# A change to a kernel

A Trainium2 kernel in raw Bass. Each change is traced through the code before it is run; then its result is given, and at the end why.

## The inputs

From the reference program:

~~~python
D_MODEL = 2048
BATCH = 1
SEQ = 512
DEPTH = 2
DEC_BATCH = 1
DEC_SEQ = 32
PAST_LEN = 256
CHUNK = 64
QBLOCK = 128
HEAD_DIM = 128
GROUP_W = D_MODEL // 4
H_FOX = GROUP_W // HEAD_DIM
H_BAND = GROUP_W // HEAD_DIM
H_SWA_Q = GROUP_W // HEAD_DIM
H_SWA_KV = H_SWA_Q // 2
H_MEM = 4
MEM_HD = GROUP_W // H_MEM
N_MEM = 256
BAND_PREV = 8
BAND_CTX = BAND_PREV * CHUNK
SWA_WINDOW = 128
SWA_PREV = SWA_WINDOW // CHUNK
REL_CLIP = 128
ROPE_THETA = 10000.0
LN_EPS = 1e-5
FORGET_BIAS_INIT = 3.0
NEG_INF = -1e30
ALPHA = (2 * DEPTH) ** 0.25
BETA = (8 * DEPTH) ** -0.25
FOX_W = H_FOX * HEAD_DIM
BAND_W = H_BAND * HEAD_DIM
SWA_Q_W = H_SWA_Q * HEAD_DIM
SWA_KV_W = H_SWA_KV * HEAD_DIM
MEM_W = H_MEM * MEM_HD
IN_SIZES = (FOX_W, FOX_W, FOX_W, H_FOX, BAND_W, BAND_W, BAND_W, SWA_Q_W, SWA_KV_W, SWA_KV_W, MEM_W, D_MODEL)
IN_TOTAL = sum(IN_SIZES)
kernel_name = 'hybrid_streaming_encoder_step'
~~~

The reference program's inputs, by name, type and shape:

~~~text
x_prompt: float32 [1, 512, 2048]
x_sample: float32 [1, 32, 2048]
cache_fox_k: float32 [2, 1, 256, 4, 128]
cache_fox_v: float32 [2, 1, 256, 4, 128]
cache_fox_logf: float32 [2, 1, 256, 4]
cache_band_k: float32 [2, 1, 256, 4, 128]
cache_band_v: float32 [2, 1, 256, 4, 128]
cache_swa_k: float32 [2, 1, 128, 2, 128]
cache_swa_v: float32 [2, 1, 128, 2, 128]
cache_mem_k: float32 [2, 1, 256, 4, 128]
cache_mem_v: float32 [2, 1, 256, 4, 128]
mem_prompt: float32 [1, 256, 2048]
ln_in_g: float32 [2048]
ln_in_b: float32 [2048]
w_in: float32 [2, 2048, 6660]
b_f: float32 [2, 4]
rel_bias: float32 [2, 4, 257]
sinks: float32 [2, 4]
w_mem_kv: float32 [2, 2048, 1024]
w_out: float32 [2, 2048, 2048]
ln_g: float32 [2, 2048]
ln_b: float32 [2, 2048]
~~~

## The kernel

This version passes the check below. Parts that the changes do not touch are left out, as marked.

~~~python
from contextlib import ExitStack
from itertools import count
import concourse.bass as bass
from concourse import mybir
ALU = mybir.AluOpType
ACT = mybir.ActivationFunctionType
F32 = mybir.dt.float32
F32R = mybir.dt.float32r
AX_X = mybir.AxisListType.X
P = 128
DM = 2048
KC = DM // P
SEQ, DEC, PAST = 512, 32, 256
TOK = SEQ + DEC
HALF = TOK // 2
DEPTH = 2
# ... lines 17 to 25 left out
TILES = [(i * P, P) for i in range(SEQ // P)] + [(SEQ, DEC)]
NT = len(TILES)
MEM_TILES = 2 * GH
HEAD_TILES = 4
# ... lines 30 to 33 left out
O_ROWS = P_ROWS + PAIR_TILES * PAIRS
WT = O_ROWS + KC
FIRST_TILES = MEM_TILES + HEAD_TILES
C0 = FIRST_TILES
LAST_ROWS = P_ROWS + PAIR_TILES * PAIRS - 2
O0 = C0 + 2
LT = O0 + 2 * KC
KS = KC // 2
UPPER, LOWER = slice(0, KS), slice(KS, KC)
# ... lines 43 to 54 left out
class Group:
    def __init__(self, blocks, cached, own, place, sink=False):
        self.blocks, self.cached, self.own, self.place, self.sink = blocks, cached, own, place, sink
        self.width = [P * len(b) for b in blocks] + [P * cached + own]
        self.at = [sum(w + 1 for w in self.width[:i]) for i in range(NT)]
# ... lines 60 to 62 left out
BAND = Group(CAUSAL, 2, DEC, [(1, 0, 2), (1, 384, 0), (2, 0, 1), (0, 0, 3), (3, 0, 4)])
SWA = Group([[0], [0, 1], [1, 2], [2, 3]], 1, DEC, [(0, 0, 1), (0, 256, 2), (1, 0, 3), (1, 256, 0), (2, 0, 4)], sink=True)
MEM = Group([[0, 1]] * 4, 2, 0, [(0, 0, 0), (0, 256, 1), (1, 0, 2), (1, 256, 3), (2, 0, 4)])
SW = sum(w + 1 for w in FOX.width)
PTW = 10 * P + 3 * DEC
PE_PLAN = [
    [("mem", 0), ("mem", 1), ("mem", 2), ("mem", 3), ("mem", 4), ("mem", 5), ("mv", 4), ("mem", 6), ("mv", 5),
# ... lines 70 to 89 stand in the diff
     ("w", 6), ("mv", 6), ("w", 7), ("mv", 7), ("tokens", 0)]]
NG = 8
GC = KC // NG
NQ = 4
GATE_STEP, GATE_LOW = 9, 32
def own(eng, *values):
    out = []
# ... lines 97 to 109 left out
def made(p, name):
    return len(BLOCKS) * p + BLOCKS.index(name) + 1
def summed_up(p, name):
    return len(WEIGHT_SUMS) * p + WEIGHT_SUMS.index(name) + 1
def token_sum(l, name):
    return len(TOKEN_SUMS) * l + TOKEN_SUMS.index(name) + 1
def ran(p, name):
    return len(PRODUCTS) * p + PRODUCTS.index(name) + 1
def taken(p, name):
    return len(TAKEN) * p + TAKEN.index(name) + 1
# ... lines 120 to 126 left out
        self.eng, self.sem, self.base, self.k = eng, sem, 0, 0
# ... lines 128 to 137 left out
def encoder_step(nc, wt, wff, bff, x_t, mem_t, fox_k, fox_v, fox_logf, band_k, band_v, swa_k, swa_v, mem_k, mem_v,
                 rel_pad, sinks, ln_gt, ln_bt, ident_d, causal_d, swa_mask_d, cos_d, sin_d,
                 y_o, fk_o, fv_o, fl_o, bk_o, bv_o, sk_o, sv_o, mk_o, mv_o):
    with ExitStack() as ctx:
        top = [nc.sbuf_base]
        top[0] += -top[0] % 64
        def sb_at(name, shape, off, dt=F32):
            return nc.alloc_sbuf_tensor_at(name, shape, dt, offset=off)
        def sb(name, shape, dt=F32):
            size = 4
            for s in shape[1:]:
                size *= s
            off = top[0]
            top[0] += size + -size % 64
            return sb_at(name, shape, off, dt)
        def sem(name):
            return ctx.enter_context(nc.semaphore(name))
# ... lines 155 to 167 stand in the diff
        LNB = sb("LNB", [P, 5, TOK])
        ones = sb("ones", [P, P])
        arena = top[0]
        MTH = sb("MTH", [P, KC, NMEM], F32R)
        MTR = sb_at("MTR", [P, KC, NMEM], top[0])
        MTL = sb("MTL", [P, KC, NMEM], F32R)
        arena_end, top[0] = top[0], arena
# ... lines 175 to 181 left out
        V = sb("V", [P, NT, HD])
        PT = sb_at("PT", [P, PTW], top[0])
        S = sb("S", [P, SW])
        KTC = sb("KTC", [P, PAST])
        VC = sb("VC", [P, 2, HD])
        sin = sb_at("sin", [P, TOK], top[0])
        BI = sb("BI", [P, SEQ + PAST + DEC])
        BD = sb("BD", [P, TOK])
        OS = sb_at("OS", [P, TOK], top[0])
        cos = sb("cos", [P, TOK])
        assert top[0] <= arena_end, (top[0], arena_end)
        top[0] = arena_end
        MT = sb_at("MT", [P, 2, NMEM], top[0])
        MVN = sb_at("MVN", [P, 2, NMEM], top[0] + 8 * NMEM)
        XR = sb_at("XR", [P, 2, TOK], top[0])
        CL = sb_at("CL", [GH, PAST], top[0] + 16 * NMEM)
        top[0] += 16 * NMEM + 4 * PAST
        ident = sb("ident", [P, P])
# ... lines 200 to 202 left out
        gT = sb("gT", [P, (DEPTH + 1) * KC])
        bT = sb("bT", [P, (DEPTH + 1) * KC])
# ... lines 205 to 211 left out
        XST = sb("XST", [P, 6, NT])
        assert top[0] <= nc.sbuf_usable_end, (top[0], nc.sbuf_usable_end)
        SPL = sb_at("SPL", [P, 5, TOK], lnb_at, F32R)
# ... lines 215 to 220 left out
        spent = [t.rearrange("p c t -> p (c t)")[:, DM * i:DM * (i + 1)] for t in (OY[:, :, :], XH[:, :, :])
                 for i in range(4)]
        o_rest = nc.dram_tensor("o_rest", (SPILLED, P, TOK), F32, kind="Internal").ap()
        nc_rows = nc.dram_tensor("nc_rows", (GH, SEQ + PAST + DEC), F32, kind="Internal").ap()
        rel_rows = nc.dram_tensor("rel_rows", (DEPTH * GH, P, RELW), F32, kind="Internal").ap()
# ... lines 226 to 229 left out
        s_x = [sem(f"s_x{i}") for i in range(NT)]
        raw = [sem("raw0"), sem("raw1")]
# ... lines 232 to 242 left out
        o_x = sem("o_x")
        o_fl = sem("o_fl")
        o_rows = sem("o_rows")
        o_y = sem("o_y")
        hi = sem("hi")
        lo = sem("lo")
# ... lines 249 to 254 stand in the diff
        x_sd = sem("x_sd")
        x_norm = sem("x_norm")
        x_turn = sem("x_turn")
        x_smp = sem("x_smp")
        x_smph = sem("x_smph")
        c_dx = sem("c_dx")
# ... lines 261 to 277 left out
        nx = sem("nx")
        to = sem("to")
        tf = sem("tf")
        xh = sem("xh")
# ... lines 282 to 346 left out
        N_TURN = 3
        def z2(slot):
            return GB[:, 2 * slot:2 * slot + 2, 0:HALF]
        def split2(t):
            return t.rearrange("p (h c) -> p h c", h=2)
        def half(h):
# ... lines 353 to 359 stand in the diff
        WHB, WLB = (t.rearrange("p s k m -> p (s k) m") for t in (WH[:, :, :, :], WL[:, :, :, :]))
        BACK = OY[:, UPPER, half(1)]
        def slot(p, name):
            i, at = p % SW_PAIRS, BLOCKS.index(name)
            if i == SW_PAIRS - 1 and name == "a22":
                at = BLOCKS.index("s1")
            return (len(BLOCKS) * i + at) % SLOTS
        def weight_block(p, name):
            at = slice(KS * slot(p, name), KS * (slot(p, name) + 1))
            return WHB[:, at, :], WLB[:, at, :]
        def weight_source(name):
            s, rows = {"a11": (0, UPPER), "s1": (0, UPPER), "a12": (0, LOWER), "s4": (0, LOWER), "a21": (1, UPPER),
                       "s3": (1, UPPER), "s2": (1, UPPER), "a22": (1, LOWER)}[name]
            return WR[:, s, rows, :]
        def x_piece(name):
            rows, h = {"t3": (UPPER, 1), "t2": (UPPER, 0), "t1": (LOWER, 1), "t4": (LOWER, 0)}[name]
            hi_part = {"t3": TX[:, 0, :, :], "t2": TX[:, 1, :, :], "t1": XH[:, UPPER, half(1)],
                       "t4": XL[:, UPPER, half(1)]}[name]
            return OY[:, rows, half(h)], hi_part, TLOW[:, rows, half(h)]
# ... lines 379 to 391 left out
        def _(sp):
            sp.dma_start(WR[:, 0, :, :], wt[0]).then_inc(raw[0], 16)
            for p in range(NQ):
                cs = slice(p * KC // NQ, (p + 1) * KC // NQ)
                sp.dma_start(MTR[:, cs, :], mem_t[:, cs, :]).then_inc(ld_mem[p], 16)
            def load_rows(i):
                t0, r = TILES[i]
                sp.dma_start(token_rows(i), x_t[t0:t0 + r, :]).then_inc(s_x[i], 16)
# ... lines 400 to 415 stand in the diff
            sp.dma_start(bF[:, :], bff).then_inc(s_const, 16)
            sp.dma_start(WFR[:, :, :], wff).then_inc(s_const, 16)
            sp.dma_start(CL[:, :], fox_logf[:, 0:PAST]).then_inc(s_const, 16)
            def load_weights(first, last, tile, row):
                with sp.Fori(first, last) as m:
                    nc.cur_bb.disable_value_cache()
                    for s in range(2):
                        sp.wait_ge(lo, m * 2 + (tile + s - 1))
                        sp.dma_start(WR[:, s, :, :], wt[m * 2 + (row + s)]).then_inc(raw[s], 16)
            def load_pair(l, i):
                p, row = l * SW_PAIRS + i, l * WT + H_ROWS + 2 * (i + 2)
                def load(s, rows, done):
                    sp.dma_start(WR[:, s, rows, :], wt[row + s][:, rows, :]).then_inc(done[s], 16)
                if i == 0:
                    sp.wait_ge(lo, l * LT + FIRST_TILES - 1)
                    load(0, UPPER, raw_u)
                    sp.wait_ge(lo, l * LT + FIRST_TILES)
                    load(1, UPPER, raw_u)
                    load(1, LOWER, raw_l)
                    load(0, LOWER, raw_l)
                    return
                sp.wait_ge(b_lo, made(p - 1, "s1"))
                load(0, UPPER, raw_u)
                sp.wait_ge(w_sum, summed_up(p - 1, "s4"))
                load(1, UPPER, raw_u)
                sp.wait_ge(b_lo, made(p - 1, "s4"))
                load(0, LOWER, raw_l)
# ... lines 443 to 449 stand in the diff
                    sp.wait_ge(b_lo, made((l + 1) * SW_PAIRS - 1, name))
                    sp.dma_start(WR[:, s, :, :], wt[l * WT + LAST_ROWS + s]).then_inc(raw[s], 16)
                for h in range(2):
                    load_weights(0, KC // 2, l * LT + O0 + h * KC, l * WT + O_ROWS)
            for g in range(NG):
                cs = slice(g * GC, (g + 1) * GC)
                sp.wait_ge(nx, KC * rounds(DEPTH, 1) + (g + 1) * GC)
                sp.dma_start(y_o[cs, :, half(1)].rearrange("c p t -> p c t"), OY[:, cs, half(1)]).then_inc(o_x, 16)
            sp.wait_ge(o_x, 16 * NG * (2 * DEPTH + 1))
        @block.tensor
        def _(pe):
            def gemm_half(n, s, hf, free, hooks={}):
# ... lines 462 to 464 left out
                for i, (w, x) in enumerate(((WH, XH), (WL, XH), (WH, XL))):
# ... lines 466 to 476 left out
            def first_out_tiles(n, m, l, middle, between, mean):
# ... lines 478 to 486 left out
                passes = list(enumerate(((WH, XH), (WL, XH), (WH, XL))))
# ... lines 488 to 600 left out
            def two_tiles(l, p, after={}):
# ... lines 602 to 612 left out
                if first:
                    pe.wait_ge(zf[0], l * (LT // 2) + C0 // 2 + 1)
# ... lines 615 to 619 left out
                if first:
                    pe.wait_ge(zf[1], l * (LT // 2) + C0 // 2 + 1)
# ... lines 622 to 722 left out
            def last_statistics():
# ... lines 724 to 729 left out
                pe.matmul(AB[:, 1, 0:HALF], ones[:, :], OY[:, KC - 1, half(1)], start=False, stop=True)
# ... lines 731 to 733 left out
            def forget(l, hs, middle):
                pe.wait_ge(ffl, l + 1)
                rnd = rounds(l, hs[-1] if l else 0)
                pe.wait_ge(xh, KC * (rnd + 1))
                if l == 0:
                    pe.wait_ge(nx, KC)
                    pe.wait_ge(x_smph, 1)
                for h in hs:
                    for k in range(KC):
                        mm = pe.matmul(AB[0:GATE_LOW + GH, h, 0:HALF], gate_chunk(k), XH[:, k, half(h)],
# ... lines 744 to 746 left out
                for k in range(KC):
                    pe.wait_ge(xl, NG * rnd + k // GC + 1)
                    for h in hs:
                        mm = pe.matmul(AB[0:GATE_LOW + GH, h, 0:HALF], gate_chunk(k), XL[:, k, half(h)],
# ... lines 751 to 753 left out
            def turn_mem(l, i):
                f = i - GH
                pe.wait_ge(tf, l * GH + max(f, 1))
                pe.wait_ge(zf[i % 2], l * (LT // 2) + i // 2 + 2)
                if f == 0:
                    pe.wait_ge(s_const, 16 * N_CONST)
                for c in range(2):
                    mm = pe.transpose(GB[:, 1 + 2 * (f % 2), P * c:P * (c + 1)],
                                      MT[:, i % 2, P * c:P * (c + 1)], ident[:, :])
                mm.then_inc(to, 1)
            def turn_x(c):
                if c == 0:
                    pe.wait_ge(s_turn, 16 * N_TURN)
                    pe.wait_ge(x_norm, NT)
                    for k in range(KC):
                        mm = pe.transpose(AB[:, 3, DEC * k:DEC * (k + 1)], XTS[0:DEC, P * k:P * (k + 1)],
                                          ident[0:DEC, 0:DEC])
                    mm.then_inc(x_turn, 1)
# ... lines 772 to 778 stand in the diff
                pe.wait_ge(hi, n + 1)
                pe.wait_ge(zf[s], l * (LT // 2) + j // 2 + 1)
                for i, (w, x) in enumerate(((WH, MTH), (WL, MTH), (WH, MTL))):
                    if i == 1:
                        pe.wait_ge(lo, n + 1)
                    for k in range(KC):
# ... lines 785 to 795 left out
            for l in range(DEPTH):
# ... lines 797 to 800 left out
                for kind, i in PE_PLAN[l]:
                    if kind == "mem":
                        mem_tile(l, i, TURNED.get(i, {}) if l == 0 else {}, last_sums if l and i == 0 else None)
                    elif kind == "forget":
# ... lines 805 to 808 left out
                for s in range(2):
                    pe.wait_ge(zf[s], l * (LT // 2) + MEM_TILES // 2 + 1)
# ... lines 811 to 815 left out
                for h in range(2):
                    n, m = l * LT + O0 + h * KC, l * (LT // 2) + (O0 + h * KC) // 2 + 1
                    def first_sums():
                        statistics(l + 1, [0])
                    def first_mean():
                        pe.wait_ge(zf[0], m + 1)
                        mean_of_first([half(h)], [h])
# ... lines 823 to 835 left out
        def _(act):
            chain = Chain(act, c_al)
            def w_hi(n, s, m):
                act.wait_ge(raw[s], 16 * m)
                act.copy(WH[:, s, :, :], WR[:, s, :, :]).then_inc(hi, 1)
# ... lines 841 to 844 left out
            def exps(g, u, places=range(NT)):
                if g is MEM:
                    act.wait_ge(mk, 5 * u + 5)
                    act.wait_ge(pv, 2 * u + 2)
                    for b, col, i in g.place:
                        r, w = TILES[i][1], g.width[i]
                        act.activation(S[0:r, g.at[i]:g.at[i] + w], AB[0:r, b, col:col + w], ACT.Exp,
                                       bias=nmx[0:r, i:i + 1], accum_out=esum[0:r, i:i + 1]).then_inc(ex, 1)
                    return
                for j in places:
# ... lines 855 to 858 left out
                    act.activation(s, s, ACT.Exp, bias=nmx[0:r, i:i + 1],
                                   accum_out=esum[0:r, i:i + 1]).then_inc(ex, 1)
            def scale_probs(g, u):
                act.wait_ge(inv_sum, u + 1)
                for i in g.order:
                    r, w = TILES[i][1], g.width[i]
                    s = S[0:r, g.at[i]:g.at[i] + w]
                    act.activation(s, s, ACT.Identity, scale=rsum[0:r, i:i + 1]).then_inc(pr, 1)
            def take_probs(g, u, vu):
                n = sum(len(b) for b in g.blocks)
                for b in range(2):
                    act.wait_ge(pt, 3 * u + b + 1)
                    act.copy(PT[:, 512 * b:512 * (b + 1)], AB[:, b, :]).then_inc(pte, 1)
# ... lines 872 to 874 left out
                act.copy(PT[0:DEC, 10 * P + 2 * DEC:PTW], AB[0:DEC, 2, 320:320 + DEC]).then_inc(pte, 1)
                act.copy(V[0:DEC, 4, :], AB[0:DEC, 2, 352:352 + P]).then_inc(vse, 1)
            def take_v(vu):
                act.wait_ge(vt, vu + 1)
                act.copy(V[:, 0:4, :], AB[:, 3, :].rearrange("p (b d) -> p b d", b=4)).then_inc(ve, 1)
            def take_o(u, c):
                act.wait_ge(pv, 2 * u + 3)
                act.copy(OY[:, c, 0:SEQ], AB[:, 3, :]).then_inc(oe, 1)
                act.wait_ge(pv, 2 * u + 4)
                act.copy(OY[:, c, SEQ:TOK], AB[:, 2, 0:DEC]).then_inc(oe, 1)
            def gate_exp(s, u):
                act.wait_ge(gd, u + 1)
                act.activation(split2(ES[:, :]), z2(s), ACT.Tanh, scale=0.5).then_inc(eg, 1)
            def last_gate_exp(h):
                act.activation(ES[:, half(h)], GB[:, 2 + h, 0:HALF], ACT.Tanh, scale=0.5).then_inc(egl, 1)
            def o_hi(c, h):
                act.copy(XH[:, c, half(h)], OY[:, c, half(h)]).then_inc(oh[h], 1)
            def k_hi(kl, w, cached):
                act.copy(KH[:, 0:w], KT[:, 0:w])
                act.wait_ge(ld_kc, 16 * (kl + 1))
                act.copy(KCH[:, 0:P * cached], KTC[:, 0:P * cached]).then_inc(kh, 1)
            def block_hi(p, name):
                i, at, l = p % SW_PAIRS, BLOCKS.index(name), p // SW_PAIRS
                if i == 0 and at < SLOTS:
                    act.wait_ge(zd, l * LT + MEM_TILES + (4 if at < 2 else 5))
# ... lines 900 to 907 left out
                act.copy(weight_block(p, name)[0], weight_source(name)).then_inc(b_hi, 1)
            def copy_product(p):
# ... lines 910 to 912 left out
                act.copy(CU[:, :], bank("p1")).then_inc(c_copy, 1)
            def x_sum_hi(l, name):
                act.wait_ge(x_sums, token_sum(l, name))
                source, hi_part, _ = x_piece(name)
                act.copy(hi_part, source).then_inc(x_thi, 1)
            def first_head(l, u, vu, kl):
# ... lines 919 to 921 left out
                act.copy(split2(KT[:, :]), z2(0)).then_inc(zf[0], 1)
# ... lines 923 to 928 left out
                act.copy(KCH, KTC[:, :]).then_inc(kh, 1)
# ... lines 930 to 937 left out
                act.copy(split2(VT[:, :]), z2(0)).then_inc(zf[0], 1)
# ... lines 939 to 943 left out
                act.copy(split2(GA[:, :]), z2(1)).then_inc(zf[1], 1)
# ... lines 945 to 948 left out
            def take_head(i, u, l):
# ... lines 950 to 953 left out
                act.copy(dst[:, 0:SEQ], AB[:, 3, :]).then_inc(oe, 1)
                act.wait_ge(pv, 2 * u + 4)
                act.copy(dst[:, SEQ:TOK], AB[:, 2, 0:DEC]).then_inc(oe, 1)
            def gate_tanh(u):
                act.wait_ge(gd, u + 1)
                act.activation(ES[:, :], GA[:, :], ACT.Tanh, scale=0.5).then_inc(eg, 1)
            def after_head(i, l, a):
# ... lines 961 to 966 left out
                else:
                    act.wait_ge(zf[1], l * (LT // 2) + MEM_TILES // 2 + 3)
# ... lines 969 to 978 left out
            def head(g, l, i, u, vu, kl):
# ... lines 980 to 983 left out
                act.copy(KCH, KTC[:, :]).then_inc(kh, 1)
# ... lines 985 to 997 left out
            def swap_halves(src, r):
# ... lines 999 to 1002 left out
                act.copy(QT[h:HD, :], src[0:h, :]).then_inc(swapped, 1)
            def take_late(u, l, at):
                act.wait_ge(pv, 2 * u + 3)
                act.wait_ge(o_head, 16 * (l * SPILLED + 2 * GH + at))
                act.copy(BD[:, 0:SEQ], AB[:, 3, :]).then_inc(oe, 1)
                act.wait_ge(pv, 2 * u + 4)
                act.copy(BD[:, SEQ:TOK], AB[:, 2, 0:DEC]).then_inc(oe, 1)
# ... lines 1010 to 1094 left out
            def last_head(l, u, kl, dm, at, d):
# ... lines 1096 to 1102 left out
                act.copy(XH[:, UPPER, half(1)], BACK).then_inc(back_hi, 1)
# ... lines 1104 to 1126 left out
                w_hi(n + 3, 1, m + 1)
# ... lines 1128 to 1135 left out
            def mem_hi(r):
                for p in range(NQ):
                    cs = slice(p * KC // NQ, (p + 1) * KC // NQ)
                    act.wait_ge(ld_mem[p], 16 * (r + 1))
                    act.copy(MTH[:, cs, :], MTR[:, cs, :]).then_inc(m_hi, 1)
# ... lines 1141 to 1143 left out
            def square(rnd, c, s, cols):
                act.wait_ge(cen, c + (rnd * KC + 1))
                act.wait_ge(sm2, c + (rnd * KC + 1))
                act.activation(SQ[s][:, cols], OY[:, c, cols], ACT.Square).then_inc(sqr, 1)
            def seed(r, h):
# ... lines 1149 to 1153 left out
                act.activation(RSTD[:, cols], SCR[:, cols], ACT.Exp, scale=-0.5).then_inc(sd, 1)
            def x_chunk(r, h, c, split=True):
                rnd, cols, at, g = rounds(r, h), half(h), r * KC + c, c // GC
                act.wait_ge(n2, NG * sums(r, h) + g + 1)
                act.activation(OY[:, c, cols], OY[:, c, cols], ACT.Identity, bias=bT[:, at:at + 1],
                               scale=gT[:, at:at + 1]).then_inc(nx, 1)
                if split or (c % GC == GC - 1 and not (r == DEPTH and h == 1)):
                    act.wait_ge(nx, rnd * KC + c + 1)
                if split:
                    act.copy(XH[:, c, cols], OY[:, c, cols]).then_inc(xh, 1)
                if c % GC == GC - 1 and not (r == DEPTH and h == 1):
                    cs = slice(g * GC, (g + 1) * GC)
                    act.dma_start(y_o[cs, :, cols].rearrange("c p t -> p c t"), OY[:, cs, cols]).then_inc(o_x, 16)
            def gate_weights(l):
                act.copy(gate_part(0), WFR[:, l * KC:(l + 1) * KC, :]).then_inc(ffh, 1)
# ... lines 1169 to 1181 stand in the diff
            def first_sum(i):
# ... lines 1183 to 1189 stand in the diff
                act.activation(spent[3 + i][0:r, :], token_rows(i), ACT.Square, bias=XST[0:r, 1, i:i + 1],
                               accum_out=XST[0:r, 2, i:i + 1]).then_inc(x_sq, 1)
            def first_seed():
                act.wait_ge(x_ve, 1)
                act.activation(XST[:, 4, :], XST[:, 3, :], ACT.Ln).then_inc(c_ax, 1)
                act.wait_ge(c_ax, 1)
                act.activation(XST[:, 4, :], XST[:, 4, :], ACT.Exp, scale=-0.5).then_inc(x_sd, 1)
# ... lines 1197 to 1206 stand in the diff
            mem_hi(0)
            act.wait_ge(s_one, 1)
            act.preload_act_table_set("natural_log_exp_and_others")
            for l in range(DEPTH):
                for kind, i in ACT_PLAN[l]:
                    if kind == "w1":
                        w_hi(1, 1, 1)
                    elif kind == "sum":
                        first_sum(i)
                    elif kind == "square":
                        first_square(i)
                    elif kind == "sample":
                        act.wait_ge(s_const, 16 * N_CONST)
                        gate_weights(0)
                        first_sample()
                    elif kind == "seed" and l == 0:
                        first_seed()
# ... lines 1224 to 1230 stand in the diff
                    elif kind == "late":
                        for c in range(KC - 3, KC):
                            x_chunk(l, 0, c)
                    else:
                        mem_done(l, i)
                x_sum_hi(l, "t3")
                x_sum_hi(l, "t2")
                act.wait_ge(ffa, l + 1)
                chain.link(act.activation(T1, T1, ACT.Exp, scale=-1.0))
                act.preload_act_table_set("natural_log")
                act.activation(T1, T1, ACT.Ln, bias=1.0).then_inc(ffe, 1)
# ... lines 1242 to 1248 left out
                for h in range(2):
                    n, m = l * LT + O0 + h * KC, l * (LT // 2) + (O0 + h * KC) // 2 + 1
                    rnd = sums(r, h)
                    if h == 1:
                        seed(r, 0)
                    for c in range(KC):
                        if h == 1 and c == KC - 1:
                            square(rnd, c, c % 2, half(h))
                            if r < DEPTH:
                                act.wait_ge(zd, n + c + 2)
                                w_hi(n + c + 2, 1, m + c // 2 + 1)
# ... lines 1260 to 1266 left out
                        square(rnd, c, c % 2, half(h))
# ... lines 1268 to 1293 left out
        def _(dve):
            chain = Chain(dve, c_da)
            def w_lo(n, s):
                dve.wait_ge(hi, n + 1)
                dve.tensor_tensor(WL[:, s, :, :], WR[:, s, :, :], WH[:, s, :, :].bitcast(F32),
                                  ALU.subtract).then_inc(lo, 1)
            def soft_in(g, u, l=None, j=None, k=0, places=range(NT)):
# ... lines 1301 to 1306 left out
                for place in places:
# ... lines 1308 to 1312 left out
                    def add(c0, c1, bias, ):
# ... lines 1314 to 1341 left out
            def invert_sums(u):
                dve.wait_ge(ex, 5 * u + 5)
                dve.reciprocal(rsum[:, 0:NT], esum[:, 0:NT]).then_inc(inv_sum, 1)
# ... lines 1345 to 1367 left out
            def rope(dst, r):
# ... lines 1369 to 1371 left out
                dve.tensor_tensor(dst[:, :], dst[:, :], QT[:, :], ALU.add).then_inc(roped, 1)
            def rope_query(src, r, u):
# ... lines 1374 to 1377 left out
                dve.tensor_tensor(QL, src[:, :], QH.bitcast(F32), ALU.subtract).then_inc(late_q, 1)
# ... lines 1379 to 1382 left out
            def k_lo(kl, w, cached):
                dve.wait_ge(kh, kl + 1)
                dve.tensor_tensor(KL[:, 0:w], KT[:, 0:w], KH[:, 0:w].bitcast(F32), ALU.subtract)
                dve.tensor_tensor(KCL[:, 0:P * cached], KTC[:, 0:P * cached], KCH[:, 0:P * cached].bitcast(F32),
                                  ALU.subtract).then_inc(k_low, 1)
# ... lines 1388 to 1409 left out
            def block_lo(p, name):
                hi_part, lo_part = weight_block(p, name)
                dve.wait_ge(b_hi, made(p, name))
                dve.tensor_tensor(lo_part, weight_source(name), hi_part.bitcast(F32), ALU.subtract).then_inc(b_lo, 1)
            def take_product(p, name, dst=None):
# ... lines 1415 to 1423 left out
                dve.tensor_tensor(out, bank(product), other, ALU.add).then_inc(c_out, 1)
            def token_sums(l, names):
                dve.wait_ge(o_x, 16 * NG * (2 * l + 1))
                dve.wait_ge(xl, NG * (2 * l + 1))
# ... lines 1428 to 1440 left out
            def x_sum_low(l, name):
# ... lines 1442 to 1444 left out
                dve.tensor_tensor(lo_part, source, hi_part.bitcast(F32), ALU.subtract).then_inc(x_tlo, 1)
# ... lines 1446 to 1526 left out
            def last_gated(h, l):
                at = half(h)
                dve.wait_ge(oe, 2 * HEADS * (l + 1) + 2)
                dve.scalar_tensor_tensor(OY[:, KC - 1, at], OY[:, KC - 1, at], 0.5, GA[:, at], ALU.mult,
                                         ALU.mult).then_inc(gdl, 1)
# ... lines 1532 to 1535 left out
            def o_lo(c, h, l):
                dve.wait_ge(oh[h], c + (l * KC + 1))
                dve.tensor_tensor(XL[:, c, half(h)], OY[:, c, half(h)], XH[:, c, half(h)].bitcast(F32),
                                  ALU.subtract).then_inc(ol[h], 1)
            def gate_early(u):
                dve.wait_ge(eg, u + 1)
                dve.scalar_tensor_tensor(ES[:, :], ES[:, :], 1.0, GA[:, :], ALU.add, ALU.mult).then_inc(early, 1)
            def gate_late(u, out):
                dve.wait_ge(early, u - u // HEADS * (HEADS - SPILLED) + 1)
                dve.wait_ge(oe, 2 * u + 4)
                dve.scalar_tensor_tensor(out[:, :], out[:, :], 0.5, ES[:, :], ALU.mult, ALU.mult).then_inc(gd, 1)
# ... lines 1547 to 1702 left out
            def centre(c, cols):
                dve.tensor_tensor(OY[:, c, cols], OY[:, c, cols], SHIFT[:, cols], ALU.subtract).then_inc(cen, 1)
            def add_up(rnd, c, cols):
                dve.wait_ge(cen, c + (rnd * KC + 1))
                dve.wait_ge(sm1, c + (rnd * KC + 1))
                dve.tensor_tensor(SUM1[:, cols], SUM1[:, cols], OY[:, c, cols], ALU.add).then_inc(sm1, 1)
            def add_squares(rnd, c, s, cols):
                dve.wait_ge(sqr, c + (rnd * KC + 1))
                dve.wait_ge(sm2, c + (rnd * KC + 2))
                dve.tensor_tensor(SUM2[:, cols], SUM2[:, cols], SQ[s][:, cols], ALU.add).then_inc(sm2, 1)
            def rstd(r, h):
                rnd, cols = sums(r, h), half(h)
                mean, mean_sq = AB[:, h, 0:HALF], AB[:, 2 + h, 0:HALF]
                ve, scr, nmr, inv = VE[:, cols], SCR[:, cols], NMR[:, cols], RSTD[:, cols]
                dve.wait_ge(m2, rnd + 1)
                dve.scalar_tensor_tensor(ve, mean_sq, EPS, scr, ALU.add, ALU.subtract).then_inc(vr, 1)
# ... lines 1719 to 1722 left out
                dve.scalar_tensor_tensor(nmr, mean, -1.0, inv, ALU.mult, ALU.mult).then_inc(bs, 1)
# ... lines 1724 to 1726 left out
            def normalise(r, h, g):
                rnd, cols, cs = sums(r, h), half(h), slice(g * GC, (g + 1) * GC)
                dve.tensor_tensor(OY[:, cs, cols], OY[:, cs, cols], across(RSTD, cols), ALU.mult).then_inc(n1, 1)
                dve.wait_ge(n1, NG * rnd + g + 1)
                if g == 0:
                    dve.wait_ge(bs, rnd + 1)
                dve.tensor_tensor(OY[:, cs, cols], OY[:, cs, cols], across(NMR, cols), ALU.add).then_inc(n2, 1)
            def last_normalise():
                rnd, cols = sums(DEPTH, 1), half(1)
                mean, mean_sq = AB[:, 1, 0:HALF], AB[:, 3, 0:HALF]
                ve, scr, inv = VE[:, cols], SCR[:, cols], RSTD[:, cols]
                def every_chunk(t):
                    return t.unsqueeze(1).broadcast_to([P, GC, HALF])
                def less_mean(g):
                    y = OY[:, g * GC:(g + 1) * GC, cols]
                    dve.tensor_tensor(y, y, every_chunk(mean), ALU.subtract).then_inc(n1, 1)
                def scaled(g):
                    y = OY[:, g * GC:(g + 1) * GC, cols]
                    dve.wait_ge(n1, NG * rnd + g + 1)
                    dve.tensor_tensor(y, y, every_chunk(inv), ALU.mult).then_inc(n2, 1)
                dve.wait_ge(m2, rnd + 1)
                dve.scalar_tensor_tensor(ve, mean_sq, EPS, scr, ALU.add, ALU.subtract).then_inc(vr, 1)
# ... lines 1749 to 1751 left out
                chain.step(dve.scalar_tensor_tensor(scr, inv, -0.5, ve, ALU.mult, ALU.mult))
                less_mean(2)
                chain.wait()
                chain.step(dve.tensor_tensor(scr, scr, inv, ALU.mult))
                less_mean(3)
                chain.wait()
                chain.step(dve.scalar_tensor_tensor(inv, scr, 1.5, inv, ALU.add, ALU.mult))
                less_mean(4)
                chain.wait()
                for g in range(NG):
# ... lines 1762 to 1764 left out
            def x_lo(r, h, g):
                rnd, cols, cs = rounds(r, h), half(h) if r else slice(0, SEQ), slice(g * GC, (g + 1) * GC)
                dve.wait_ge(xh, rnd * KC + (g + 1) * GC)
                dve.tensor_tensor(XL[:, cs, cols], OY[:, cs, cols], XH[:, cs, cols].bitcast(F32), ALU.subtract) \
                    .then_inc(xl, 1)
            def gate_weights_low(l):
                dve.wait_ge(ffh, l + 1)
                dve.tensor_tensor(gate_part(GATE_LOW), WFR[:, l * KC:(l + 1) * KC, :], gate_part(0).bitcast(F32),
                                  ALU.subtract).then_inc(ffl, 1)
            def take_turned(l, f):
                dve.wait_ge(to, l * GH + f + 1)
                dve.wait_ge(o_mv[f % 2], 16 * (l * (GH // 2) + f // 2 + 1))
                dve.tensor_copy(MVN[:, f % 2, :], GB[:, 1 + 2 * (f % 2), 0:NMEM]).then_inc(tf, 1)
            def first_sum(i):
                r = TILES[i][1]
                dve.wait_ge(s_x[i], 16)
# ... lines 1781 to 1787 stand in the diff
                ve, inv, t = XST[:, 3, :], XST[:, 4, :], XST[:, 5, :]
                dve.wait_ge(x_sq, NT)
                dve.tensor_scalar(ve, XST[:, 2, :], 1.0 / DM, EPS, ALU.mult, ALU.add).then_inc(x_ve, 1)
                dve.wait_ge(x_sd, 1)
                chain.link(dve.scalar_tensor_tensor(t, inv, -0.5, ve, ALU.mult, ALU.mult))
                chain.link(dve.tensor_tensor(t, t, inv, ALU.mult))
                chain.link(dve.scalar_tensor_tensor(inv, t, 1.5, inv, ALU.add, ALU.mult))
            def first_norm(i):
                r, x = TILES[i][1], token_rows(i)
                dve.tensor_scalar(x, x, XST[0:r, 1, i:i + 1], XST[0:r, 4, i:i + 1], ALU.add, ALU.mult) \
                    .then_inc(x_norm, 1)
            def first_sample():
                def every_token(t):
                    return t[:, 0:KC].unsqueeze(2).broadcast_to([P, KC, DEC])
                dve.wait_ge(x_turn, 1)
                x = OY[:, :, SEQ:TOK]
# ... lines 1804 to 1817 stand in the diff
            for released, count in ((zd, 1), (zf[0], 1), (zf[1], 1), (tf, 1), (gd, 1), (oe, 2), (pv, 2), (sm1, 1),
                                    (sm2, 2)):
                dve.sem_inc(released, count)
            dve.memset(one[:, :], 1.0)
            dve.memset(ones[:, :], 1.0 / DM).then_inc(s_one, 1)
            dve.wait_ge(s_one, 1)
# ... lines 1824 to 1827 left out
            for l in range(DEPTH):
                chain = chains["ln" if l else "first"]
                for kind, i in DVE_PLAN[l]:
                    if kind == "w1":
                        w_lo(1, 1)
                        first_mean(0)
# ... lines 1834 to 1843 stand in the diff
                        rstd(l, 1)
                    elif kind == "norm" and l == 0:
                        first_norm(i)
                    elif kind == "norm":
                        normalise(l, 1, i)
# ... lines 1849 to 1855 stand in the diff
                    elif kind == "w":
                        w_lo(l * LT + i + 2, i % 2)
                    elif kind == "late":
                        for g in range(NG - 3, NG):
                            x_lo(l, 0, g)
                    else:
# ... lines 1862 to 1866 left out
                chain.link(dve.tensor_scalar(split2(LF), AB[0:GH, 0:2, 0:HALF], bf, None, ALU.add))
                chain.link(dve.tensor_tensor(LF, LF, T1, ALU.add))
                dve.scalar_tensor_tensor(T1, LF, -1.0, LF, ALU.mult, ALU.max).then_inc(ffa, 1)
                x_sum_low(l, "t3")
                dve.wait_ge(ffe, l + 1)
                dve.scalar_tensor_tensor(LF, LF, 0.0, T1, ALU.min, ALU.subtract).then_inc(flr, 1)
# ... lines 1873 to 1876 left out
                chain.step(dve.tensor_tensor_scan(NR[:, 0:SEQ], unit.broadcast_to([GH, SEQ]), LF[:, 0:SEQ], 0.0,
                                                  ALU.mult, ALU.subtract))
                chain.link(dve.tensor_tensor_scan(NR[:, SEQ:SEQ + PAST], unit.broadcast_to([GH, PAST]),
                                                  CL[:, :], 0.0, ALU.mult, ALU.subtract))
                dve.tensor_tensor_scan(NR[:, SEQ + PAST:], unit.broadcast_to([GH, DEC]), LF[:, SEQ:TOK],
                                       NR[:, SEQ + PAST - 1:SEQ + PAST], ALU.mult, ALU.subtract).then_inc(ncr, 1)
# ... lines 1883 to 1893 left out
                for h in range(2):
                    n, m = l * LT + O0 + h * KC, l * (LT // 2) + (O0 + h * KC) // 2 + 1
                    rnd, cols = sums(r, h), half(h)
                    def residual(c, s):
                        dve.wait_ge(zd, n + c + 2)
                        dve.wait_ge(ld_xr[s], 16 * (l * KC + h * (KC // 2) + c // 2 + 1))
                        dve.scalar_tensor_tensor(OY[:, c, cols], XR[:, s, cols], ALPHA, GB[:, 2 * s + h, 0:HALF],
                                                 ALU.mult, ALU.add).then_inc(zf[s], 1)
# ... lines 1902 to 1938 left out
        def _(pool):
            for i, done in enumerate((o_k, o_v, o_mv[0], o_mv[1])):
                pool.dma_start(rsum[i:i + 1, NT:NT + 1], ident_d[0:1, 0:1]).then_inc(done, 16)
            for l in range(DEPTH):
# ... lines 1943 to 1957 left out
                for i in range(2 * GH):
# ... lines 1959 to 1975 left out
                    if g is FOX:
# ... lines 1977 to 1980 left out
                        pool.tensor_tensor(BD[0:DEC, SEQ:TOK], BI[0:DEC, SEQ + PAST:], causal[0:DEC, 0:DEC],
                                           ALU.add).then_inc(bdr, 1)
# ... lines 1983 to 1986 left out
                    else:
                        pool.wait_ge(zf[0], l * (LT // 2) + MEM_TILES // 2 + 2)
# ... lines 1989 to 1991 left out
                    else:
                        pool.wait_ge(zf[0], l * (LT // 2) + MEM_TILES // 2 + 3)
# ... lines 1994 to 2009 left out
                for j in range(PAIRS):
# ... lines 2011 to 2029 left out
                    if j:
                        pool.wait_ge(o_x, 16 * NG * (2 * l + 1))
                        pool.wait_ge(b_pe, ran(d, "p7"))
                        pool.dma_start(BACK, y_o[UPPER, :, half(1)].rearrange("c p t -> p c t")).then_inc(ld_back, 16)
# ... lines 2034 to 2052 left out
                for h in range(2):
                    def load_residual(c, s):
                        pool.wait_ge(zf[s], l * (LT // 2) + (O0 + h * KC) // 2 + c // 2 + 1)
# ... lines 2056 to 2058 left out
                if l + 1 < DEPTH:
                    pool.wait_ge(zf[1], (l + 1) * (LT // 2) + 1)
# ... lines 2061 to 2155 left out
~~~

## The check

Each version is built for the chip and then run in the instruction-level simulator with its race detector on. The run must end, and the outputs must be finite and agree with the reference within bounds. A version can fail by a data race, a semaphore race, a deadlock, NaN or inf, wrong values, a read of memory that it has not written, or a refusal by the build. The simulator fills memory that was never written with NaN and refuses most reads of bytes that still belong to an earlier tile.

## Change 1, to the kernel above

~~~diff
--- before.py
+++ after.py
@@ -70,20 +70,21 @@
      ("mem", 7), ("mv", 6), ("forget", 0)],
     [("mem", 0), ("mem", 1), ("mem", 2), ("forget", 0), ("mem", 3), ("mem", 4), ("mem", 5), ("mv", 4), ("mem", 6),
      ("mv", 5), ("mem", 7), ("mv", 6), ("forget", 1)]]
-TURNED = {5: {2: 0, 4: 1, 7: 2, 9: 3, 12: 4, 14: 5}, 6: {2: 6, 4: 7, 7: 8, 9: 9, 12: 10, 14: 11},
-          7: {1: 12, 3: 13, 5: 14, 7: 15}}
+TURNED = {6: {1: 0, 2: 1, 4: 2, 6: 3, 8: 4, 10: 5, 12: 6, 14: 7},
+          7: {0: 8, 2: 9, 4: 10, 6: 11, 8: 12, 10: 13, 12: 14, 14: 15}}
+ACT_SUMS = (0, 2)
 ACT_PLAN = [
-    [("w1", 0), ("sum", 0), ("square", 0), ("mem", 0), ("square", 1), ("square", 2), ("mem", 1), ("square", 3),
-     ("square", 4), ("seed", 0), ("mem", 2), ("mem", 3), ("mem", 4), ("sample", 0), ("x", 0), ("x", 1), ("x", 2),
-     ("mem", 5), ("x", 3), ("x", 4), ("x", 5), ("mem", 6), ("x", 6), ("x", 7), ("mem", 7)],
+    [("w1", 0), ("sum", 0), ("mem", 0), ("square", 0), ("sum", 2), ("mem", 1), ("square", 1), ("square", 2),
+     ("mem", 2), ("square", 3), ("square", 4), ("seed", 0), ("mem", 3), ("mem", 4), ("x", 0), ("sample", 0), ("x", 1),
+     ("x", 2), ("mem", 5), ("x", 3), ("x", 4), ("x", 5), ("mem", 6), ("x", 6), ("x", 7), ("mem", 7)],
     [("seed", 0), ("mem", 0), ("late", 0), ("mem", 1), ("x", 0), ("mem", 2), ("x", 1), ("x", 2), ("x", 3), ("mem", 3),
      ("x", 4), ("mem", 4), ("x", 5), ("mem", 5), ("x", 6), ("x", 7), ("mem", 6), ("mem", 7)]]
 DVE_PLAN = [
-    [("w1", 0), ("sum", 1), ("sum", 2), ("w", 0), ("sum", 3), ("sum", 4), ("w", 1), ("rstd", 0), ("norm", 0),
-     ("w", 2), ("norm", 1), ("norm", 2), ("norm", 3), ("norm", 4), ("w", 3), ("sample", 0), ("x", 0), ("x", 1),
-     ("w", 4), ("x", 2), ("mv", 4), ("x", 3), ("w", 5), ("x", 4), ("x", 5), ("mv", 5), ("x", 6), ("x", 7),
-     ("low", 0), ("low", 1), ("low", 2), ("low", 3), ("low", 4), ("mv", 6), ("low", 5), ("low", 6), ("low", 7),
-     ("mv", 7), ("w", 6), ("w", 7), ("tokens", 0)],
+    [("w1", 0), ("w", 0), ("sum", 1), ("mean", 2), ("w", 1), ("sum", 3), ("sum", 4), ("w", 2), ("rstd", 0),
+     ("norm", 0), ("norm", 1), ("norm", 2), ("norm", 3), ("norm", 4), ("w", 3), ("sample", 0), ("w", 4), ("x", 0),
+     ("x", 1), ("x", 2), ("low", 0), ("mv", 4), ("x", 3), ("low", 1), ("w", 5), ("low", 2), ("x", 4), ("low", 3),
+     ("x", 5), ("mv", 5), ("x", 6), ("x", 7), ("low", 4), ("low", 5), ("low", 6), ("low", 7), ("mv", 6),
+     ("w", 6), ("mv", 7), ("w", 7), ("tokens", 0)],
     [("rstd", 0), ("norm", 0), ("w", 0), ("norm", 1), ("late", 0), ("w", 1), ("low", 0), ("norm", 2), ("norm", 3),
      ("w", 2), ("low", 1), ("norm", 4), ("low", 2), ("low", 3), ("w", 3), ("norm", 5), ("low", 4), ("w", 4),
      ("norm", 6), ("norm", 7), ("low", 5), ("w", 5), ("mv", 4), ("low", 6), ("low", 7), ("mv", 5),
@@ -155,13 +156,14 @@
         GB = ctx.enter_context(nc.psum_tensor("GB", [P, 4, 512], F32))
         AB = ctx.enter_context(nc.psum_tensor("AB", [P, 4, 512], F32))
         XH = sb("XH", [P, KC, TOK], F32R)
-        XT = sb_at("XT", [P, NT - 1, DM], top[0])
+        XTB = sb_at("XTB", [P, 2, DM], top[0] + 4 * KS * TOK)
         XL = sb("XL", [P, KC, TOK], F32R)
         TLOW = sb_at("TLOW", [P, KC, TOK], top[0], F32R)
         OY = sb("OY", [P, KC, TOK])
         WR = sb("WR", [P, 2, KC, P])
         WH = sb("WH", [P, 2, KC, P], F32R)
         WL = sb("WL", [P, 2, KC, P], F32R)
+        XTA = sb_at("XTA", [P, 2, DM], top[0])
         TX = sb("TX", [P, 2, KS, HALF], F32R)
         lnb_at = top[0]
         XTS = sb_at("XTS", [P, DM], top[0])
@@ -249,6 +251,7 @@
         zd = sem("zd")
         zf = [sem("zf0"), sem("zf1")]
         x_sum = sem("x_sum")
+        x_sum_a = sem("x_sum_a")
         x_mean = sem("x_mean")
         x_sq = sem("x_sq")
         x_ve = sem("x_ve")
@@ -353,7 +356,7 @@
             return slice(h * HALF, (h + 1) * HALF)
         def token_rows(i):
             r = TILES[i][1]
-            return XT[0:r, i, :] if i < NT - 1 else XTS[0:r, :]
+            return XTS[0:r, :] if i == NT - 1 else (XTA[0:r, i, :] if i < 2 else XTB[0:r, i - 2, :])
         def bank(name):
             at = {"p1": 0, "p7": 2, "p6": 1, "p2": 3, "p5": 0, "p3": 1, "p4": 3}[name]
             return GB[:, at, 0:HALF]
@@ -400,16 +403,18 @@
             def load_first(n):
                 sp.wait_ge(lo, n - 1)
                 sp.dma_start(WR[:, n % 2, :, :], wt[n]).then_inc(raw[n % 2], 16)
+            sp.dma_start(WR[:, 1, :, :], wt[1]).then_inc(raw[1], 16)
             load_rows(0)
-            sp.dma_start(WR[:, 1, :, :], wt[1]).then_inc(raw[1], 16)
+            load_first(2)
             load_rows(1)
-            load_first(2)
             load_rows(2)
+            load_first(3)
             load_rows(3)
             load_rows(4)
+            load_first(4)
             for dst, src in ((ident, ident_d), (gT, ln_gt), (bT, ln_bt)):
                 sp.dma_start(dst[:, :], src).then_inc(s_turn, 16)
-            load_first(3)
+            load_first(5)
             for dst, src in ((causal, causal_d), (swam, swa_mask_d)):
                 sp.dma_start(dst[:, :], src).then_inc(s_const, 16)
             sp.dma_start(snk[:, :], sinks.partition_broadcast(P)).then_inc(s_const, 16)
@@ -443,7 +448,7 @@
                 sp.wait_ge(b_lo, made(p - 1, "a22"))
                 load(1, LOWER, raw_l)
             for l in range(DEPTH):
-                load_weights(2 if l == 0 else 0, FIRST_TILES // 2, l * LT, l * WT)
+                load_weights(3 if l == 0 else 0, FIRST_TILES // 2, l * LT, l * WT)
                 for i in range(SW_PAIRS):
                     load_pair(l, i)
                 for s, name in ((0, "s4"), (1, "a22")):
@@ -772,7 +777,7 @@
                 if c >= 3:
                     pe.wait_ge(nx, c - 2)
                 for i in range(NT - 1):
-                    mm = pe.transpose(AB[:, c % 3, P * i:P * (i + 1)], XT[:, i, P * c:P * (c + 1)], ident[:, :])
+                    mm = pe.transpose(AB[:, c % 3, P * i:P * (i + 1)], token_rows(i)[:, P * c:P * (c + 1)], ident[:, :])
                 mm.then_inc(x_turn, 1)
             def mem_tile(l, j, turned, middle=None):
                 s, n = j % 2, l * LT + j
@@ -1169,13 +1174,16 @@
             def mem_done(l, j):
                 n, s = l * LT + j, j % 2
                 act.wait_ge(zd, n + 2)
-                w_hi(n + 2, s, l * (LT // 2) + j // 2 + 2)
+                if l:
+                    w_hi(n + 2, s, l * (LT // 2) + j // 2 + 2)
                 if j >= 2:
                     if j - 2 < GH:
                         act.wait_ge(o_mk[s], 16 * (l * (GH // 2) + (j - 2) // 2 + 1))
                     else:
                         act.wait_ge(to, l * GH + j - 2 - GH + 1)
                 act.copy(MT[:, s, :], GB[:, 2 * s, 0:NMEM]).then_inc(zf[s], 1)
+                if l == 0:
+                    w_hi(n + 2, s, j // 2 + 2)
                 if j < GH:
                     act.wait_ge(zf[s], l * (LT // 2) + j // 2 + 2)
                     act.dma_start(mk_o[l, j], MT[:, s, :]).then_inc(o_mk[s], 16)
@@ -1183,7 +1191,7 @@
                 r = TILES[i][1]
                 act.wait_ge(s_x[i], 16)
                 act.activation(spent[i][0:r, :], token_rows(i), ACT.Identity,
-                               accum_out=XST[0:r, 0, i:i + 1]).then_inc(x_sum, 1)
+                               accum_out=XST[0:r, 0, i:i + 1]).then_inc(x_sum_a, 1)
             def first_square(i):
                 r = TILES[i][1]
                 act.wait_ge(x_mean, i + 1)
@@ -1197,10 +1205,13 @@
             def first_sample():
                 act.wait_ge(x_smp, 1)
                 act.copy(XH[:, :, SEQ:TOK], OY[:, :, SEQ:TOK]).then_inc(x_smph, 1)
-            def first_hi(g):
+            def first_affine(g):
                 for c in range(g * GC, (g + 1) * GC):
-                    act.wait_ge(nx, c + 1)
-                    act.copy(XH[:, c, 0:SEQ], OY[:, c, 0:SEQ]).then_inc(xh, 1)
+                    act.wait_ge(x_turn, c + 2)
+                    act.activation(OY[:, c, 0:SEQ], AB[:, c % 3, :], ACT.Identity, bias=bT[:, c:c + 1],
+                                   scale=gT[:, c:c + 1]).then_inc(nx, 1)
+                act.wait_ge(x_smp, 1)
+                act.wait_ge(nx, (g + 1) * GC)
                 cs = slice(g * GC, (g + 1) * GC)
                 act.dma_start(y_o[cs].rearrange("c p t -> p c t"), OY[:, cs, :]).then_inc(o_x, 16)
             w_hi(0, 0, 1)
@@ -1224,7 +1235,7 @@
                     elif kind == "seed":
                         seed(l, 1)
                     elif kind == "x" and l == 0:
-                        first_hi(i)
+                        first_affine(i)
                     elif kind == "x":
                         for c in range(i * GC, (i + 1) * GC):
                             x_chunk(l, 1, c)
@@ -1781,7 +1792,10 @@
                 dve.tensor_reduce(XST[0:r, 0, i:i + 1], token_rows(i), AX_X, ALU.add).then_inc(x_sum, 1)
             def first_mean(i):
                 r = TILES[i][1]
-                dve.wait_ge(x_sum, i + 1)
+                if i in ACT_SUMS:
+                    dve.wait_ge(x_sum_a, ACT_SUMS.index(i) + 1)
+                else:
+                    dve.wait_ge(x_sum, sum(k not in ACT_SUMS for k in range(i)) + 1)
                 dve.tensor_scalar(XST[0:r, 1, i:i + 1], XST[0:r, 0, i:i + 1], -1.0 / DM, None, ALU.mult) \
                     .then_inc(x_mean, 1)
             def first_rstd():
@@ -1804,14 +1818,14 @@
                 chain.link(dve.tensor_tensor(x, AB[:, 3, :].rearrange("p (c t) -> p c t", c=KC), every_token(gT),
                                              ALU.mult))
                 dve.tensor_tensor(x, x, every_token(bT), ALU.add).then_inc(x_smp, 1)
-            def first_affine(g):
+            def first_hi(g):
                 for c in range(g * GC, (g + 1) * GC):
-                    dve.wait_ge(x_turn, c + 2)
-                    dve.tensor_scalar(OY[:, c, 0:SEQ], AB[:, c % 3, :], gT[:, c:c + 1], bT[:, c:c + 1], ALU.mult,
-                                      ALU.add).then_inc(nx, 1)
-            def first_sample_low():
+                    dve.wait_ge(nx, c + 1)
+                    dve.tensor_copy(XH[:, c, 0:SEQ], OY[:, c, 0:SEQ]).then_inc(xh, 1)
+            def first_sample_low(rows):
                 dve.wait_ge(x_smph, 1)
-                dve.tensor_tensor(XL[:, :, SEQ:TOK], OY[:, :, SEQ:TOK], XH[:, :, SEQ:TOK].bitcast(F32), ALU.subtract)
+                dve.tensor_tensor(XL[:, rows, SEQ:TOK], OY[:, rows, SEQ:TOK], XH[:, rows, SEQ:TOK].bitcast(F32),
+                                  ALU.subtract)
             dve.memset(XST[:, :, :], 1.0)
             dve.memset(WFF[:, :].bitcast(F32), 0.0)
             dve.memset(esum[:, :], 1.0)
@@ -1834,10 +1848,12 @@
                     elif kind == "sum":
                         first_sum(i)
                         first_mean(i)
+                    elif kind == "mean":
+                        first_mean(i)
                     elif kind == "sample":
                         first_sample()
                     elif kind == "x":
-                        first_affine(i)
+                        first_hi(i)
                     elif kind == "rstd" and l == 0:
                         first_rstd()
                     elif kind == "rstd":
@@ -1849,7 +1865,9 @@
                     elif kind == "low":
                         if l == 0 and i == 0:
                             gate_weights_low(0)
-                            first_sample_low()
+                            first_sample_low(UPPER)
+                        if l == 0 and i == NG // 2:
+                            first_sample_low(LOWER)
                         x_lo(l, 1 if l else 0, i)
                     elif kind == "tokens":
                         token_sums(l, ["t3", "t2"])
~~~

### Trace

1. Hunks in order.
 - TURNED moves the 16 token transposes into mem tiles 6 and 7. ACT_PLAN and DVE_PLAN for layer 0 are reordered. ACT_SUMS is added.
 - XT is split into XTB (upper part of XL) and XTA (on TX). `x_sum_a` is a new semaphore. `token_rows` is redirected.
 - SP: the order of row and weight loads changes, tiles 4 and 5 go through `load_first`, and `load_weights` starts at 3.
 - `turn_x` reads `token_rows(i)`.
 - `mem_done`: in layer 0 `w_hi` moves behind the MT copy.
 - `first_sum` on ACT increments `x_sum_a`. `first_affine` moves to ACT and `first_hi` to DVE.
 - `first_mean` waits are split, and `first_sample_low` is split by rows.

2. Space. XTA is 2·2048·4 = 16384 bytes, and TX is 2·8·272·4 = 17408, so XTS/LNB starts above it. XTB starts at 4·8·544 = 17408 inside XL (34816 bytes) and ends at 33792. Both fit. XTB covers only chunks 8 to 15 of XL.

3. Does XL get written while XTB is live? `low` 0..3 write chunks 0..7 and `first_sample_low(UPPER)` writes rows 0..7, all below XTB. `first_sample_low(LOWER)` and `low` 4 come after DVE `("x", 7)`, which waits `nx` 16. ACT's chunk 15 waited `x_turn` 17, the last transpose. TX is first written by `x_sum_hi`, after ACT's own `("x", 7)`. Both overlays are closed.

4. SP and raw counts. `load_first(n)` waits `lo` ≥ n−1, so tile n−2 is fully split: n=2 needs 1, n=3 needs 2, n=4 needs 3, n=5 needs 4. `load_weights` at m=3 waits lo ≥ 5, then 6, and loads tiles 6 and 7. raw[0] reaches 16, 32, 48, 64 for tiles 0, 2, 4, 6, matching `j // 2 + 2`. No tile is skipped or loaded twice.

5. Early cycle check.
 - DVE w1 needs hi 2 (ACT w1), and mean 0 needs `x_sum_a` 1 (ACT sum 0).
 - DVE w0 needs hi 3, from `mem_done(0)`, which needs zd 2 (tile 0) and raw[0] 32, whose load waits lo 1.
 - ACT square 0 needs `x_mean` 1. ACT sum 2 needs rows 2, behind lo 1 only. DVE mean 2 needs `x_sum_a` 2.
 - DVE w1 (tile 3) needs hi 4 from `mem_done(1)`: zd 3, load behind lo 2.
 - Rows 3 and 4 sit behind lo 2. Squares 1 and 2 need `x_mean` 3, and squares 3 and 4 need 5.
 - DVE w2 needs hi 5 from `mem_done(2)`, which ACT runs before square 3. `rstd` then gets `x_sq` 5 and `x_sd`.
 No cycle here.

6. Sum counts. Tile 1 waits `x_sum` 0+1 = 1, tile 3 waits 2, tile 4 waits 3. Tiles 0 and 2 wait `x_sum_a` 1 and 2. `x_mean` is incremented in order 0,1,2,3,4, as the squares need. Each semaphore has one incrementing engine.

7. Scratch. ACT sums use spent[0] and spent[2] in OY; squares use spent[3] to spent[7]. DVE writes OY and XH only after `x_sq` 5 and `x_sum_a` 2, so those rows are free.

8. Tile 6. It needs hi 7 (`mem_done(4)`, ahead of ACT x0), zf[0] ≥ 4 (one initial, plus mem 0, 2, 4), and at pass 1 `pe.wait_ge(lo, n + 1)` = 7, which is DVE `("w", 4)`. DVE now runs `("sample", 0)` before `("w", 4)`, and `first_sample` waits `x_turn` 1, produced by hook 1 of tile 6. Is this a cycle? If hook 1 runs in pass 0, before the lo wait, no. If hooks run only in a later pass, PE waits for lo 7 and DVE for `x_turn` 1. The lines that place hooks (785 to 795) are left out. Formerly the first turn was in tile 5, whose lo 6 preceded `sample`, so the old plan does not settle it. The keys spread evenly over 0..15, which suits either k of the first pass or a count over all 48 matmuls in threes; hook 1 falls in pass 0 under both readings. This stays open, not shown as a fault.

9. Remaining turns. Turn 3 waits nx 1, turn 7 waits nx 5, produced by ACT x0 to x2. ACT x0 also waits `x_smp`, available after `x_turn` 1 by the DVE sample. DVE `x` 3 needs nx 8, whose transpose is turn 7 in tile 6 at key 14, so `("w", 5)` for tile 7 does not depend on tile 7. Tile 7 needs hi 8 from ACT `mem` 5, after x2, and zf[1] 4 from the same call. Turn 8 needs nx 6. Chunk 15 needs `x_turn` 17 from key 14. These complete.

10. The mem transposes. PE mv 4 needs zf[0] 4 and the constants, behind lo 4. mv 5 after tile 6 needs zf[1] 4, from ACT mem 5. `mem_done(6)` waits `to` 1 and `mem_done(7)` waits `to` 2, both issued before tile 7. mv 6 needs tf 2, from DVE mv 4. DVE w6 now precedes mv 7, and hi 9 comes from `mem_done(6)`; no block.

11. `mem_done` reorder. Both the MT copy and `w_hi` still follow `zd` ≥ n+2, so tile n has finished with WH and GB. An earlier `zf` releases bank 2s, already copied.

12. PSUM. `turn_x(c)` reuses bank c%3 after nx c−2, whose increment rides on the ACT read of chunk c−3. AB bank 3 is read by DVE alone, and `forget` waits nx 16. Different engines never share a live bank; the collision the Trainium skill describes in "PSUM — Partial Sum Buffer" is avoided.

13. New operands. ACT reads PSUM and writes SBUF with [P,1] scale and bias, as ACTIVATE allows. gT and bT reach it through PE's `s_turn` wait and `x_turn`. DVE copies OY to XH after nx. The y_o DMA waits `x_smp` and nx (g+1)·2, covering both writers of its source.

14. Readers of XH/XL. `forget` waits xh 16, `x_smph` and, for k=8, xl 5; the LOWER sample write precedes the xl increment of `low` 4 on the same queue. `gate_weights_low` waits ffh, from ACT `sample` before x1, and DVE asks for it after x2, satisfied by then since ACT runs sample first.

15. Weighing. Every printed dependency closes. The riskiest new access is the write of XL's upper half over XTB, closed by `first_hi`'s `dve.wait_ge(nx, c + 1)` at c = 15. The remaining risk is the sample/lo order of step 8, a deadlock only if hooks sit after pass 0. The forecast is a pass.

Verdict before the run: it passes the check (chance of passing: 77 in 100).

### Result

The version passed the check. It also gave the right result on a Trainium2 chip.

## Why change 1 passed

A near version failed with a data race:

~~~text
RaceCondition: Single-core race (core 0)
WRITE(XL_51) without proper synchronization with prior op READ(XT_50) which is PE instruction #369, but this WRITE is only synchronized with PE instructions through #360.
Prior Instruction I-1135 :  PE Matmult out=[dt.float32@AB_set+256:[[2048, 128], [1, 128]]] in=[dt.float32@ident_85_set:[[128, 128], [1, 128]], dt.float32@XT_50_set+4864:[[8192, 128], [1, 128]]] start_tensor_calc=True stop_tensor_calc=True is_transpose=True tile_size=(128, 128) tile_position=(0, 0) 
[cut]
~~~

From that version to this one:

~~~diff
--- before.py
+++ after.py
@@ -83,7 +83,7 @@
     [("w1", 0), ("w", 0), ("sum", 1), ("mean", 2), ("w", 1), ("sum", 3), ("sum", 4), ("w", 2), ("rstd", 0),
      ("norm", 0), ("norm", 1), ("norm", 2), ("norm", 3), ("norm", 4), ("w", 3), ("sample", 0), ("w", 4), ("x", 0),
-     ("x", 1), ("x", 2), ("low", 0), ("mv", 4), ("x", 3), ("low", 1), ("low", 2), ("w", 5), ("x", 4), ("low", 3),
-     ("x", 5), ("low", 4), ("mv", 5), ("x", 6), ("low", 5), ("x", 7), ("low", 6), ("low", 7), ("mv", 6),
-     ("mv", 7), ("w", 6), ("w", 7), ("tokens", 0)],
+     ("x", 1), ("x", 2), ("low", 0), ("mv", 4), ("x", 3), ("low", 1), ("w", 5), ("low", 2), ("x", 4), ("low", 3),
+     ("x", 5), ("mv", 5), ("x", 6), ("x", 7), ("low", 4), ("low", 5), ("low", 6), ("low", 7), ("mv", 6),
+     ("w", 6), ("mv", 7), ("w", 7), ("tokens", 0)],
     [("rstd", 0), ("norm", 0), ("w", 0), ("norm", 1), ("late", 0), ("w", 1), ("low", 0), ("norm", 2), ("norm", 3),
      ("w", 2), ("low", 1), ("norm", 4), ("low", 2), ("low", 3), ("w", 3), ("norm", 5), ("low", 4), ("w", 4),
@@ -157,5 +157,5 @@
         AB = ctx.enter_context(nc.psum_tensor("AB", [P, 4, 512], F32))
         XH = sb("XH", [P, KC, TOK], F32R)
-        XT = sb_at("XT", [P, NT - 1, DM], top[0])
+        XTB = sb_at("XTB", [P, 2, DM], top[0] + 4 * KS * TOK)
         XL = sb("XL", [P, KC, TOK], F32R)
         TLOW = sb_at("TLOW", [P, KC, TOK], top[0], F32R)
@@ -164,4 +164,5 @@
         WH = sb("WH", [P, 2, KC, P], F32R)
         WL = sb("WL", [P, 2, KC, P], F32R)
+        XTA = sb_at("XTA", [P, 2, DM], top[0])
         TX = sb("TX", [P, 2, KS, HALF], F32R)
         lnb_at = top[0]
@@ -356,5 +357,5 @@
         def token_rows(i):
             r = TILES[i][1]
-            return XT[0:r, i, :] if i < NT - 1 else XTS[0:r, :]
+            return XTS[0:r, :] if i == NT - 1 else (XTA[0:r, i, :] if i < 2 else XTB[0:r, i - 2, :])
         def bank(name):
             at = {"p1": 0, "p7": 2, "p6": 1, "p2": 3, "p5": 0, "p3": 1, "p4": 3}[name]
@@ -777,5 +778,5 @@
                     pe.wait_ge(nx, c - 2)
                 for i in range(NT - 1):
-                    mm = pe.transpose(AB[:, c % 3, P * i:P * (i + 1)], XT[:, i, P * c:P * (c + 1)], ident[:, :])
+                    mm = pe.transpose(AB[:, c % 3, P * i:P * (i + 1)], token_rows(i)[:, P * c:P * (c + 1)], ident[:, :])
                 mm.then_inc(x_turn, 1)
             def mem_tile(l, j, turned, middle=None):
@@ -1822,7 +1823,8 @@
                     dve.wait_ge(nx, c + 1)
                     dve.tensor_copy(XH[:, c, 0:SEQ], OY[:, c, 0:SEQ]).then_inc(xh, 1)
-            def first_sample_low():
+            def first_sample_low(rows):
                 dve.wait_ge(x_smph, 1)
-                dve.tensor_tensor(XL[:, :, SEQ:TOK], OY[:, :, SEQ:TOK], XH[:, :, SEQ:TOK].bitcast(F32), ALU.subtract)
+                dve.tensor_tensor(XL[:, rows, SEQ:TOK], OY[:, rows, SEQ:TOK], XH[:, rows, SEQ:TOK].bitcast(F32),
+                                  ALU.subtract)
             dve.memset(XST[:, :, :], 1.0)
             dve.memset(WFF[:, :].bitcast(F32), 0.0)
@@ -1864,5 +1866,7 @@
                         if l == 0 and i == 0:
                             gate_weights_low(0)
-                            first_sample_low()
+                            first_sample_low(UPPER)
+                        if l == 0 and i == NG // 2:
+                            first_sample_low(LOWER)
                         x_lo(l, 1 if l else 0, i)
                     elif kind == "tokens":
~~~

The riskiest place is the overlay of the token rows on `XL`. The lower-part writes now start after DVE's `("x", 2)`, which has waited only for `nx` 6, while chunks 6 to 15 may still be transposed.

In the near version `XT` began at the base of `XL` and filled 32768 of its 34816 bytes. The message names a PE read at `XT_50_set+4864` going to `AB_set+256`. Since 4864 = 2·2048 + 768, this is token tile 2, chunk 6, at byte 19456. The unsplit `first_sample_low` wrote sample columns of all 16 chunks, and for chunk 8 these start at 8·2176 + 2048 = 19456. That write is likely the one reported; the message names only `XL_51`. `("low", 0)` also overlapped tile 0's rows there.

Now `XTB` starts at `4 * KS * TOK` = 17408, where chunk 8 begins, and `XTA` lies in `TX`. `first_sample_low(UPPER)` and `("low", 0)` to `("low", 3)` stay below 17408. `first_sample_low(LOWER)` and `("low", 4)` follow `("x", 7)`, whose `dve.wait_ge(nx, c + 1)` reaches 16; ACT raised that after `act.wait_ge(x_turn, c + 2)` = 17, the last transpose. The rule, that a write must be ordered after the earlier read of those bytes, comes from the message.

The trace in hindsight. The forecast was right. Step 3 decided it: the lower writes lie below `XTB`, the upper ones follow `nx` 16, and `TX` is written later. Step 2's bytes recount correctly (16384 of 17408; 17408 to 33792).

Step 5 is false in "Squares 1 and 2 need `x_mean` 3, and squares 3 and 4 need 5": `act.wait_ge(x_mean, i + 1)` gives 2, 3, 4 and 5 for squares 1 to 4. Its conclusion of no cycle stands.

Step 8 rested on left-out hook placement and guessed two readings. The pass settles that no deadlock arises there, though not which reading holds.

To carry over. When writes into a buffer are moved ahead of the last reads of data overlaid on it, compute the byte range of every moved write, narrow sample columns included, and match it to the reads its wait already covers.
